# A change to a kernel

A Trainium2 kernel in Tile. Each change is traced through the code before it is run; then its result is given, and at the end why.

## The inputs

From the reference program:

~~~python
D_MODEL = 1024
BATCH = 1
SEQ = 1024
DEPTH = 1
EPS = 1e-6
A_WIDTH = 768
A_GROUPS = 4
A_GROUP_DIM = A_WIDTH // A_GROUPS
CHUNK = 128
B_PATTERNS = ((128, 1), (512, 4), (2048, 16))
B_GROUPS = len(B_PATTERNS)
B_HEADS_PER_GROUP = 4
B_HEADS = B_GROUPS * B_HEADS_PER_GROUP
B_HEAD_DIM = 64
B_QKV_WIDTH = B_HEADS * B_HEAD_DIM
B_OUT_WIDTH = B_HEADS_PER_GROUP * B_HEAD_DIM
BLOCK = 128
MEM_LEN = 256
M_HEADS = 4
M_HEAD_DIM = 128
M_WIDTH = M_HEADS * M_HEAD_DIM
N_BRANCHES = 3
REL_BUCKETS = 32
REL_MAX_DISTANCE = 2048
IN_SIZES = (A_WIDTH, A_WIDTH, A_WIDTH,
            B_QKV_WIDTH, B_QKV_WIDTH, B_QKV_WIDTH, B_OUT_WIDTH,
            M_WIDTH, M_WIDTH,
            N_BRANCHES * D_MODEL)
IN_TOTAL = sum(IN_SIZES)
_first_inputs = first_inputs
_narrow_inputs = first_inputs
SSM_GROUP = 16
SSM_GROUPS = D_MODEL // 64
SSM_WIDTH = SSM_GROUPS * SSM_GROUP
SSM_STATE = 64
DIFF_HEADS = D_MODEL // 256
DIFF_HEAD_DIM = 64
SWA_Q_HEADS = D_MODEL // 256
WINDOW = 128
def setup_inputs(seed=0):
    out = dict(first_inputs(seed))
    for name, value in second_inputs(seed + 1).items():
        if name != "x":
            out[name + "_2"] = value
    return out
def setup_inputs(seed=0):
    import zlib
    import numpy as np
    out = dict(_drawn_inputs(seed))
    spreads = {}
    factors = {'norm_gain_2': 4.228,
     'ssm_lam_re_2': 64.0,
     'ssm_lam_im_2': 13.908,
     'ssm_log_step_2': 4.008,
     'ssm_b_re_2': 3.707,
     'ssm_b_im_2': 34.595,
     'ssm_c_re_2': 3.7,
     'ssm_c_im_2': 30.508,
     'ssm_d_2': 3.159,
     'glu_w_2': 3.814,
     'glu_b_2': 8.0,
     'diff_subln_2': 8.0,
     'swa_sinks_2': 64.0}
    for name, (base, spread) in spreads.items():
        noise = np.random.default_rng([zlib.crc32(name.encode()), seed]).standard_normal(out[name].shape)
        drawn = base * np.exp(spread * noise) if base else spread * noise
        out[name] = __import__('jax').numpy.asarray(drawn.astype(out[name].dtype))
    for name, factor in factors.items():
        out[name] = (out[name] * factor).astype(out[name].dtype)
    return out
~~~

## The kernel

This version passes the check below. Parts that the changes do not touch are left out, as marked.

~~~python
import heapq
import math
from contextlib import ExitStack
import concourse.bass as bass
import concourse.tile as tile
from concourse import mybir
import concourse._compat as _compat
def _quiet(msg, *args, **kwargs):
    pass
_compat.warn_once_per_call_stack = _quiet
_compat.log.warn_once_per_call_stack = _quiet
F32 = mybir.dt.float32
F32R = mybir.dt.float32r
AF = mybir.ActivationFunctionType
OP = mybir.AluOpType
AX = mybir.AxisListType
PSUM = bass.MemoryType.PSUM
DRAM = bass.MemoryType.DRAM
P = 128
S = 1024
D = 1024
EPS = 1e-6
# ... lines 23 to 29 left out
class Ev:
    __slots__ = ("t",)
    def __init__(self, t=None):
        self.t = t
class Res:
# ... lines 35 to 38 left out
    def take(self, n):
        return max(heapq.heappop(self.free) for _ in range(n))
class Task:
    __slots__ = ("gen", "prio", "seq", "t", "te", "eng", "wait", "done", "name")
LAT = {"PE": 0.2, "ACT": 0.17, "DVE": 0.17, "POOL": 0.2, "DMA": 0.0}
def _where(name, gen):
    out = [name]
    while gen is not None and gen.gi_frame is not None:
        out.append(f"{gen.gi_code.co_name}:{gen.gi_frame.f_lineno}")
        if gen.gi_code.co_name == "acq":
            out.append(gen.gi_frame.f_locals["res"])
        gen = gen.gi_yieldfrom
    return "/".join(out)
class Sched:
    def __init__(self):
        self.clk = {"PE": 0.0, "ACT": 0.0, "DVE": 0.0, "POOL": 0.0, "DMA": 0.0, "HW": 0.0}
# ... lines 55 to 57 left out
        self.cur = None
    def spawn(self, gen, prio, name=""):
        t = Task()
        t.gen, t.prio, t.seq, t.wait, t.name = gen, prio, self.n, None, name
        t.t = self.cur.t if self.cur is not None else 0.0
        t.te, t.eng = t.t, None
        t.done = Ev()
        self.n += 1
        self.tasks.append(t)
        return t.done
    def op(self, eng, cost):
        c = self.cur
        start = max(self.clk[eng], (c.te if eng == "PE" else c.te + 0.06) if c.eng == eng else c.t)
        self.clk[eng] = c.te = start + cost
        c.t = c.te + LAT[eng]
        c.eng = eng
# ... lines 74 to 81 left out
    def run(self):
        while any(not t.name.startswith("w_") for t in self.tasks):
# ... lines 84 to 95 left out
            if isinstance(best.wait, Ev) and best.wait.t > best.t:
# ... lines 97 to 105 left out
TABLES = {AF.Exp: "e", AF.Tanh: "eg", AF.Gelu: "g", AF.Sin: "s"}
class Eng:
    def __init__(self, sched, name, eng):
        self.s, self.name, self.eng = sched, name, eng
    def __getattr__(self, fn):
        real = getattr(self.eng, fn)
        name, s = self.name, self.s
        def call(*a, **k):
            r = real(*a, **k)
            out = k["out"] if "out" in k else a[0]
            n = out.free_size()
            if name == "DVE":
                ins = [x for x in list(a[1:]) + list(k.values()) if isinstance(x, bass.AP)]
                n = max([n] + [x.free_size() for x in ins])
                sb = all(x.space == out.space for x in ins) and bass.MemoryType.PSUM not in str(out.space)
                if fn == "reciprocal":
                    c = 0.06 + 8.3e-3 * n
                elif fn in ("tensor_copy", "tensor_scalar", "memset") and sb:
                    c = 0.066 + 0.52e-3 * n
                else:
                    c = 0.066 + 1.04e-3 * n
                if fn in ("scalar_tensor_tensor", "tensor_scalar"):
                    c += 0.04
            elif name == "ACT":
                c = 0.1 + 0.83e-3 * n + (0.19 if k.get("accum_out") is not None else 0.0)
                need = TABLES.get(a[2])
                if need and s.table not in need:
                    s.table = need[0]
                    c += 1.28
            else:
                c = 0.3 + 0.164 * n if k.get("op") == OP.pow else 0.1 + (0.7e-3 if fn == "memset" else 1.0e-3) * n
            s.op(name, c)
            return r
        return call
class Kern:
    def __init__(self, tc, I, out, dbg=None):
        self.tc, self.nc, self.I, self.out, self.dbg = tc, tc.nc, I, out, dbg
        s = self.s = Sched()
        nc = self.nc
        self.A = Eng(s, "ACT", nc.scalar)
        self.V = Eng(s, "DVE", nc.vector)
        self.G = Eng(s, "POOL", nc.gpsimd)
        self.R = {"t4": Res(20), "t2": Res(6), "t1": Res(4), "mm": Res(3), "x": Res(5),
                  "raw": Res(3), "whl": Res(4), "st": Res(4), "dp": Res(0), "wp": Res(0)}
        self.nm = 0
# ... lines 151 to 154 left out
    def acq(self, res, n=1):
        r = self.R[res]
        while len(r.free) < n:
            yield lambda: len(r.free) >= n
        t = r.take(n)
        c = self.s.cur
        if t > c.t:
            c.t = t
            c.eng = None
            yield
    def rel(self, res, n=1):
        t = self.s.cur.t
        for _ in range(n):
            heapq.heappush(self.R[res].free, t)
# ... lines 169 to 171 left out
    def t4(self, dt=F32, n="t4"):
        return self.t4p.tile([P, 1024], dt, name=self._name(n), tag="t4")
    def t2(self, dt=F32, n="t2", w=512):
        return self.t2p.tile([P, w], dt, name=self._name(n), tag="t2")
    def t1(self, dt=F32, n="t1"):
        return self.t1p.tile([P, 264], dt, name=self._name(n), tag="t1")
    def ps(self, tag):
        return self.psp[tag].tile([P, 512], F32, name=self._name("ps" + tag), tag=tag)
    def pso(self):
        return self.ps("x")[:, 0:256]
    def small(self, n, name):
        return self.smp.tile([P, n], F32, name=self._name(name), tag=f"sm{n}", bufs={16: 4, 20: 3}.get(n, 6))
    def mm(self, out, lhsT, rhs, start, stop):
        self.nc.tensor.matmul(out, lhsT, rhs, start=start, stop=stop)
        n = rhs.free_size()
        m = lhsT.free_size()
        c = max(n, 64) / 2400.0 + 0.002
        if lhsT.dtype != F32R:
            c = max(4 * c, 0.16) if m > 64 else 2 * c
        self.s.op("PE", c)
    def tr(self, out, in_):
        k = in_.shape[0]
        self.nc.tensor.transpose(out, in_, self.ident[:k, :k])
        self.s.op("PE", 0.113)
    def dma(self, out, in_, kb=512, eng=None):
        (eng or self.nc.sync).dma_start(out, in_)
        c = self.s.cur
        clk = self.s.clk
        if c.eng != "DMA":
            c.te = c.t
        clk["HW"] = max(clk["HW"], c.te) + 0.47
        clk["DMA"] = max(clk["DMA"], clk["HW"] + 0.7) + kb / 352.0
        c.t = max(c.t, clk["DMA"] + 0.95)
        c.eng = "DMA"
    def hilo(self, hi, lo, src):
# ... lines 207 to 213 left out
        self.dma(dst, bass.AP(tensor=src_ap.tensor, offset=src_ap.offset + off, ap=[[0, P], [1, n]]), 64)
# ... lines 215 to 237 left out
    def w_conv(self):
        for w in self.wq:
            for g in w.grans:
# ... lines 241 to 243 left out
                hi = self.wp.tile([P, 1024], F32R, name=self._name("whi"), tag="whi")
                lo = self.wp.tile([P, 1024], F32R, name=self._name("wlo"), tag="wlo")
# ... lines 246 to 253 left out
    def unitA(self, w, xh, xl, tsl, deps, cont, prio, kdeps=None):
# ... lines 255 to 257 left out
        ps = self.ps("mm")[:, :256]
# ... lines 259 to 278 left out
                    pss.append(self.ps("mm")[:, :256])
# ... lines 280 to 297 left out
        ps = self.ps("mm")
# ... lines 299 to 315 left out
    def norm_rows(self, src, h, wrow, brow=None):
        ss = self.small(4, "nss")
        self.A.activation(h, src, AF.Square, accum_out=ss[:, 0:1])
# ... lines 319 to 326 left out
    def transpose_hilo(self, h, dst):
        for half in range(2):
            yield from self.acq("x")
            ps = self.ps("x")
            for j in range(4):
                k = half * 4 + j
# ... lines 333 to 335 left out
            oh, ol = dst(half)
            yield from self.hilo(oh, ol, psv)
            self.rel("x")
        yield
    def headnorm(self, ps, nh, hd, eps_add, mul):
        n = nh * hd
        yield from self.acq("t1")
        qn = self.t1(F32, "qn")
        st = self.small(12, "hst")
        v = qn[:, :n].rearrange("p (h d) -> p h d", h=nh)
        self.A.activation(qn[:, :n], ps, AF.Square)
        yield
        self.V.tensor_reduce(st[:, 0:nh], v, axis=AX.X, op=OP.add)
        if mul is None:
# ... lines 350 to 352 left out
        self.rstd_pow(st[:, 8:8 + nh], st[:, 4:4 + nh])
        yield
        self.V.tensor_mul(v, ps.rearrange("p (h d) -> p h d", h=nh), st[:, 8:8 + nh, None].to_broadcast([P, nh, hd]))
        self.rel("mm")
        yield
        return qn
    def headnorm_T(self, ps, nh, hd, eps_add, mul, keep=False):
        qn = yield from self.headnorm(ps, nh, hd, eps_add, mul)
        yield from self.acq("x")
        pst = self.ps("x")
        for j in range(2):
            self.tr(pst[:, j * P:(j + 1) * P], qn[:, j * P:(j + 1) * P])
        pv = pst[:, 0:256].rearrange("p (h t) -> p h t", h=2)
        if keep:
            yield
            return pv, qn
        self.rel("t1")
        yield
        return pv
    def run(self, upto=99):
        tc, nc, I = self.tc, self.nc, self.I
        with ExitStack() as ctx:
# ... lines 375 to 378 left out
            self.wp = ctx.enter_context(tc.tile_pool(name="w", bufs=4))
            self.t4p = ctx.enter_context(tc.tile_pool(name="t4", bufs=20))
            self.t2p = ctx.enter_context(tc.tile_pool(name="t2", bufs=6))
            self.t1p = ctx.enter_context(tc.tile_pool(name="t1", bufs=4))
            self.psp = {}
            for tag, n in (("mm", 3), ("x", 5)):
                self.psp[tag] = ctx.enter_context(tc.tile_pool(name="ps" + tag, bufs=n, space=PSUM))
            self.dp = ctx.enter_context(tc.tile_pool(name="dram", bufs=1, space=DRAM))
# ... lines 387 to 392 left out
    def plan(self):
        I = self.I
# ... lines 395 to 420 left out
        for th in range(2):
# ... lines 422 to 448 left out
    def main(self, upto):
        tc, nc, I, s = self.tc, self.nc, self.I, self.s
# ... lines 451 to 453 left out
        self.G.affine_select(self.ident, self.ident, pattern=[[1, P]], base=0, channel_multiplier=-1,
                             compare_op=OP.not_equal, fill=1.0)
# ... lines 456 to 469 left out
    def x_norm(self):
        I, s = self.I, self.s
# ... lines 472 to 474 left out
        evs = []
        def one(b):
# ... lines 477 to 534 left out
    def dense_b(self):
        I, s = self.I, self.s
        self.og_d = [self.dp.tile([S, 264], F32, name=f"og{g}_d") for g in range(3)]
        self.bias_ev = [Ev() for _ in range(3)]
        s.spawn(self.bias_prep(), 30, "bias_prep")
        hh, hl = self.hk()
        self.b_done = []
        for g in range(3):
            grp = Grp()
            grp.g = g
            grp.k_ev, grp.v_ev = [Ev() for _ in range(8)], [Ev() for _ in range(8)]
            grp.kalloc, grp.valloc, grp.balloc = [Ev(), Ev()], Ev(), Ev()
# ... lines 547 to 564 left out
    def bias_prep(self):
        yield self.x_started
        I = self.I
# ... lines 568 to 581 left out
        rel = oht[0:32, 400:412]
        self.dma(rel, I["rel_bias"], 2)
        yield
        row = self.t2()[0:4, 0:384]
        for g in range(3):
# ... lines 587 to 598 left out
            self.dma(rep_d[g], bass.AP(tensor=rb_d.tensor, offset=rb_d[g].offset, ap=[[384, 4], [0, P], [1, 384]]), 768)
# ... lines 600 to 602 left out
    def b_alloc(self, grp):
        g = grp.g
# ... lines 605 to 615 stand in the diff
        grp.bias = self.t4(F32, "bias").rearrange("p (h k) -> p h k", h=4)
        nk = 256 if g < 2 else P
        self.dma(grp.bias[:, :, :nk], bass.AP(tensor=self.rep_d.tensor, offset=self.rep_d[g].offset + 127,
                                              ap=[[383, P], [384 * P, 4], [1, nk]]))
        grp.balloc.t = self.s.cur.t
    def k_evac(self, grp, b, ps):
        half = b // 4
        yield grp.kalloc[half]
        pst, qn = yield from self.headnorm_T(ps, 4, 64, 0, 1.0 / 64, True)
        if b == 0:
            yield self.wqk_ev
        kT = qn[:, 0:256].rearrange("p (r t) -> p r t", r=2)
        self.A.activation(kT, pst, AF.Copy, scale=self.bwqk[:, 2:3])
# ... lines 629 to 644 stand in the diff
        yield grp.valloc
        self.A.activation(grp.V[b // 4][:, b % 4, :], ps, AF.Copy)
        self.rel("mm")
        grp.v_ev[b].t = self.s.cur.t
# ... lines 649 to 661 stand in the diff
            c0, blks = ((b - 1) * P, [b - 1, b]) if b else (0, [0])
        elif g == 1:
            c0, blks = (b // 2) * 256, ([b - 1, b] if b % 2 else [b])
        else:
            c0, blks = (b // 2) * 256, [b]
        yield grp.balloc
        yield from self.acq("t4", 2)
        sc = self.t4(F32, "sc").rearrange("p (h k) -> p h k", h=4)
        PT = self.t4(F32, "PT").rearrange("p (h k q) -> p h k q", h=4, k=2)
        yield from self.acq("t1")
        rows = self.t1(F32, "rows")
# ... lines 673 to 710 stand in the diff
            h = 2 * pr + s
            bt = grp.bias[:, h, 256 - n:256] if g < 2 else grp.bias[:, h, 0:P]
            self.V.tensor_tensor_reduce(out=sc[:, h, :n], in0=psS[:, s, u0:u0 + n], in1=bt, scale=1.0, scalar=LOW,
                                        op0=OP.add, op1=OP.max, accum_out=m[:, s:s + 1])
        self.rel("x")
        self.V.tensor_scalar(rows[:, 256 + 2 * pr:258 + 2 * pr], m, -1.0, None, op0=OP.mult)
        yield
        for s in range(2):
            h = 2 * pr + s
            self.A.activation(sc[:, h, :n], sc[:, h, :n], AF.Exp, bias=rows[:, 256 + h:257 + h],
                              accum_out=rows[:, 260 + h:261 + h])
# ... lines 722 to 758 left out
    def combine_all(self):
        evs = []
# ... lines 761 to 777 left out
    def combine_b(self, b, before):
        V, A = self.V, self.A
# ... lines 780 to 790 left out
        nm = c[:, 0:4]
# ... lines 792 to 804 left out
        V.tensor_scalar(den, den, 0.5, None, op0=OP.mult)
# ... lines 806 to 817 left out
        pst = self.ps("x")
# ... lines 819 to 827 left out
        I, V, A, cp = self.I, self.V, self.A, self.cp
# ... lines 829 to 835 left out
        self.G.affine_select(wsn, wsn, pattern=[[0, 4], [-1, P]], base=0, channel_multiplier=1, compare_op=OP.is_ge,
                             fill=0.0)
        yield
        yield from self.acq("x")
        ps = self.ps("x")
# ... lines 841 to 852 left out
        ps = self.ps("x")
# ... lines 854 to 866 left out
        ps = self.ps("x")
# ... lines 868 to 886 left out
        I, s = self.I, self.s
# ... lines 888 to 906 left out
        left = [24]
# ... lines 908 to 981 left out
        V = self.V
# ... lines 983 to 1000 left out
        ps = self.ps("x")
# ... lines 1002 to 1011 left out
        cp, I = self.cp, self.I
# ... lines 1013 to 1017 left out
        ps = self.ps("x")
# ... lines 1019 to 1026 left out
        yh, yl, done = [None] * n, [None] * n, [Ev() for _ in range(n)]
# ... lines 1028 to 1087 left out
        I, s = self.I, self.s
# ... lines 1089 to 1111 left out
        I, s = self.I, self.s
# ... lines 1113 to 1176 left out
        V, A, s = self.V, self.A, self.s
        pst = yield from self.headnorm_T(ps, 2, P, P * EPS, None)
# ... lines 1179 to 1188 left out
        psS = self.ps("x").rearrange("p (s k) -> p s k", s=2)
# ... lines 1190 to 1196 left out
        pr = self.t2(F32, "mpr").rearrange("p (s k) -> p s k", s=2)
# ... lines 1198 to 1251 left out
        I, V, A, cp = self.I, self.V, self.A, self.cp
# ... lines 1253 to 1258 left out
        rows = mt[0:40, 0:P]
# ... lines 1260 to 1264 left out
        ps = self.ps("x")
# ... lines 1266 to 1275 left out
        V.tensor_scalar(c, c, 0.5, None, op0=OP.mult)
# ... lines 1277 to 1324 left out
        V = self.V
# ... lines 1326 to 1334 left out
    def ssm_prep(self):
        I, V, A, G = self.I, self.V, self.A, self.G
        dp = self.dp
# ... lines 1338 to 1346 left out
        t2 = ta[:, 504:792].rearrange("p (c n) -> p c n", c=2)
# ... lines 1348 to 1369 left out
        mag, ang, kk, r, t0, t1 = new(), new(), new(), new(), new(), new()
# ... lines 1371 to 1377 left out
        V.tensor_scalar(kk, kk, MAGIC, None, op0=OP.add)
        V.tensor_scalar(kk, kk, MAGIC, None, op0=OP.subtract)
# ... lines 1380 to 1402 left out
        V.tensor_scalar(am1, abr, 1.0, None, op0=OP.subtract)
# ... lines 1404 to 1426 left out
        self.s.cur.t = t
# ... lines 1428 to 1449 left out
        for pr in range(8):
# ... lines 1451 to 1499 left out
        hi, lo, m_ev = {}, {}, [[Ev() for _ in range(8)] for _ in range(2)]
# ... lines 1501 to 1526 left out
    def out_proj_1(self):
        I, s, V, A = self.I, self.s, self.V, self.A
# ... lines 1529 to 1533 left out
        hi, lo, m_ev, xs, x_ev, xload = self.o1
        left = [4] * 8
        for th in range(2):
# ... lines 1537 to 1559 left out
    def finish_1(self, b, x2):
        A, V, s = self.A, self.V, self.s
# ... lines 1562 to 1564 left out
        s.cur.t = t
# ... lines 1566 to 1568 left out
        A.activation(junk, x2, AF.Square, accum_out=ss[:, 0:1])
# ... lines 1570 to 1574 left out
        evs = []
        def one(half):
# ... lines 1577 to 1585 left out
            for j in range(4):
                k = half * 4 + j
                A.activation(h[:, j * P:(j + 1) * P], ps[:, j * P:(j + 1) * P], AF.Identity,
                             scale=self.modc[:, 1, k:k + 1], bias=self.modc[:, 0, k:k + 1])
# ... lines 1590 to 1595 left out
        for half in range(2):
# ... lines 1597 to 1601 left out
    def block2(self, upto):
        I, s, V, A = self.I, self.s, self.V, self.A
        hh, hl = self.hk()
        self.y_d = [self.dp.tile([P, S], F32, name=f"y{k}_d") for k in range(6)]
        self.y_ev = [Ev() for _ in range(6)]
        if self.dbg is not None:
            for e in self.h_ev:
# ... lines 1609 to 1615 stand in the diff
            if h < 3:
# ... lines 1617 to 1620 left out
        if self.dbg is not None:
# ... lines 1622 to 1634 left out
        self.s.cur.t = t
        self.rel("t4")
    def dense_u(self):
# ... lines 1638 to 1640 left out
        U = [self.t4(F32, "U").rearrange("p (g k h) -> p g k h", g=8, k=8) for _ in range(2)]
        left = [8]
        done = Ev()
        w = self.w["u"]
        for j in range(8):
            def cont(ps, j=j):
                for i in range(2):
                    self.A.activation(U[i][:, :, 7 - j, :], ps[:, i * P:(i + 1) * P].rearrange("p (g h) -> p g h", g=8),
                                      AF.Copy)
                self.rel("mm")
                left[0] -= 1
                if left[0] == 0:
                    done.t = s.cur.t
                yield
            yield from self.unitA(w, hh, hl, slice(j, j + 8 * 127 + 1, 8), self.h_ev if j == 0 else [], cont, 20)
# ... lines 1656 to 1662 stand in the diff
        yield self.ssmp_ev
# ... lines 1664 to 1677 left out
        def win(pr):
            yield from self.acq("t1")
            wi = self.t1(F32, "wi")[:, 0:256].rearrange("p (c t) -> p c t", c=2)
            self.dma(wi, self.Win_d[:, pr], 128)
            yield
            yield from self.acq("x")
            ps = self.ps("x")[:, 0:256].rearrange("p (c t) -> p c t", c=2)
            for sx in range(2):
                for c in range(2):
                    self.mm(ps[sx * 64:(sx + 1) * 64, c, :], wi[:, c, sx * 64:(sx + 1) * 64],
                            UT[pr // 4][:, 2 * (pr % 4) + sx, :], True, True)
            self.rel("t1")
            yield
# ... lines 1691 to 1697 stand in the diff
        yield from self.acq("t2", 4)
        WoZ = []
        for i in range(2):
            z = self.t2(F32, "WoZ").rearrange("p (s c q) -> p s c q", s=2, c=2)
            G.memset(z, 0.0)
            WoZ.append(z)
        Yg = [self.t4(F32, "Yg").rearrange("p (g c) -> p g c", g=8) for _ in range(2)]
        for q in range(4):
# ... lines 1706 to 1716 left out
            for g4 in range(4):
                g = q * 4 + g4
                pr, sx = g // 2, g % 2
# ... lines 1720 to 1760 left out
        V.tensor_scalar(gb, gb, 0.5, None, op0=OP.mult)
# ... lines 1762 to 1764 left out
        V = self.V
# ... lines 1766 to 1797 left out
    def dense_glu(self):
        V, A, s = self.V, self.A, self.s
        yield self.glu_ev
        w = self.w["glu"]
        evs = []
        for e in range(2):
            left, left_ev = [2], [Ev()]
# ... lines 1805 to 1834 left out
    def diff_prep(self):
        I, V, A = self.I, self.V, self.A
# ... lines 1837 to 1857 left out
        self.lam_ev.t = self.s.cur.t
# ... lines 1859 to 1881 stand in the diff
        hh, hl = self.hk()
# ... lines 1883 to 1885 left out
        H = Grp()
# ... lines 1887 to 1893 stand in the diff
        s.spawn(self.diff_alloc(H), 25, "diff_alloc")
# ... lines 1895 to 1900 left out
        def units_k(th):
            tsl = slice(th * 512, (th + 1) * 512)
            def cont(ps):
# ... lines 1904 to 1913 stand in the diff
            for e in self.h_ev[4 * th:4 * th + 4]:
                yield e
            yield from self.unitB(wk, slice(0, P), hh, hl, tsl, [], cont, 20)
            if th:
                wk.done()
        def units_q(th):
# ... lines 1920 to 1934 stand in the diff
            yield from self.unitB(wq, slice(0, P), hh, hl, tsl, [], cont, 20)
            if th:
                wq.done()
        def units_v(bs):
            for b in bs:
                def cont(ps, b=b):
                    A.activation(H.V[b // 4][:, b % 4, :], ps, AF.Copy)
# ... lines 1942 to 1964 left out
        prev = []
        for i in range(8):
            prev.append(s.spawn(self.diff_block(H, i, prev[i - 2:i - 1] if i >= 2 else []), 22, "diff"))
    def diff_block(self, H, i, before):
        s, V, A = self.s, self.V, self.A
        h, n, th = H.h, (i + 1) * P, i // 4
# ... lines 1971 to 1973 left out
        yield H.k_ev[0]
# ... lines 1975 to 1983 stand in the diff
        def stream(sx):
            sc = pr[sx]
            for ch in range(nch):
                c0 = ch * 512
                wd = min(512, n - c0)
# ... lines 1989 to 2016 stand in the diff
        V.tensor_scalar(cf, st[:, 6:7], r[:, 1:2], self.lam[:, 3:4], op0=OP.mult, op1=OP.mult)
# ... lines 2018 to 2021 left out
        def trs(k0, nk):
# ... lines 2023 to 2028 left out
            PT = self.t2(F32, "dPT")
            A.activation(PT[:, :nk * P], pt[:, :nk * P], AF.Copy)
            self.rel("x")
            return PT
        parts = []
        for k0 in range(0, i + 1, 4):
# ... lines 2035 to 2041 stand in the diff
        yield from self.acq("x")
        psO = self.ps("x")[:, 0:P]
        for k0, nk, PT in parts:
            for k in range(nk):
                b = k0 + k
                self.mm(psO, PT[:, k * P:(k + 1) * P], H.V[b // 4][:, b % 4, (h % 2) * P:(h % 2 + 1) * P], b == 0, b == i)
# ... lines 2048 to 2055 left out
        A.activation(junk, o, AF.Square, accum_out=st[:, 11:12])
# ... lines 2057 to 2072 left out
        H.left -= 1
# ... lines 2074 to 2084 stand in the diff
        yield from self.acq("t4")
        H.z = self.t4(F32, "zd")
        w = self.w[("zd", H.h)]
        for th in range(2):
            tsl = slice(th * 512, (th + 1) * 512)
            yield from self.unitB(w, slice(0, P), hh, hl, tsl, [], self.z_evac(H.z[:, tsl], H.z_ev[th]), 20)
# ... lines 2091 to 2098 stand in the diff
        W_.valloc.t = self.s.cur.t
        yield from self.acq("t4", 1)
        W_.bias = self.t4(F32, "wbias").rearrange("p (h k) -> p h k", h=4)
        W_.sink = self.cp.tile([P, 4], F32, name="sink")
        self.bcast_row(W_.sink, I["swa_sinks_2"], 4)
        d = W_.bias[:, 3]
        G.iota(d, pattern=[[-1, 256]], base=P, channel_multiplier=1, allow_small_or_imprecise_dtypes=True)
        G.affine_select(d, d, pattern=[[-1, 256]], base=P, channel_multiplier=1, compare_op=OP.is_ge, fill=1e32)
        G.affine_select(d, d, pattern=[[1, 256]], base=-1, channel_multiplier=-1, compare_op=OP.is_ge, fill=1e32)
# ... lines 2108 to 2110 left out
        W_.balloc.t = self.s.cur.t
        for th in range(2):
# ... lines 2113 to 2115 left out
    def dense_swa(self, H3):
        s, V, A = self.s, self.V, self.A
        hh, hl = self.hk()
        W_ = Grp()
        W_.kalloc, W_.valloc, W_.balloc, W_.qalloc, W_.Q = Ev(), Ev(), Ev(), [Ev(), Ev()], {}
        W_.k_ev, W_.v_ev, W_.q_ev = [Ev(), Ev()], [Ev(), Ev()], [[Ev(), Ev()], [Ev(), Ev()]]
        W_.left = [4, 4]
        s.spawn(self.swa_alloc(W_), 25, "swa_alloc")
        w = self.w["wk"]
        for th in range(2):
            tsl = slice(th * 512, (th + 1) * 512)
            def cont(ps, th=th, tsl=tsl):
# ... lines 2128 to 2140 stand in the diff
            yield from self.unitB(w, slice(0, P), hh, hl, tsl, [], cont, 20)
        w.done()
        w = self.w["wv"]
        for th in range(2):
# ... lines 2145 to 2167 left out
        for th in range(2):
            tsl = slice(th * 512, (th + 1) * 512)
            for j in range(2):
                def cont(ps, th=th, j=j):
                    yield W_.qalloc[th]
# ... lines 2173 to 2181 stand in the diff
                    W_.q_ev[th][j].t = s.cur.t
                yield from self.unitB(wq[j], slice(0, P), hh, hl, tsl, [], cont, 20)
                if th:
                    wq[j].done()
        prev = []
        for b in range(8):
            prev.append(s.spawn(self.swa_block(W_, b, prev[b - 2:b - 1] if b >= 2 else []), 22, "swa"))
        wz = [self.w[("zw", j)] for j in range(2)]
        for th in range(2):
# ... lines 2191 to 2205 left out
    def swa_block(self, W_, b, before):
        s, V, A = self.s, self.V, self.A
        th = b // 4
        for e in before:
            yield e
        blks = [b - 1, b] if b else [0]
        nb = len(blks)
        c0, n = blks[0] * P, nb * P
# ... lines 2214 to 2223 left out
        sc = self.t4(F32, "wsc").rearrange("p (h k) -> p h k", h=4)
        PT = [self.t2(F32, "wPT").rearrange("p (h k q) -> p h k q", h=2, k=2) for _ in range(2)]
        st = self.small(20, "wst")
        def pair(kv):
# ... lines 2228 to 2236 stand in the diff
                V.tensor_tensor_reduce(out=sc[:, h, :n], in0=psS[:, sx, :n], in1=W_.bias[:, h, 256 - n:256], scale=1.0,
                                       scalar=W_.sink[:, h:h + 1], op0=OP.add, op1=OP.max, accum_out=st[:, h:h + 1])
            self.rel("x")
            V.tensor_scalar(st[:, 4 + 2 * kv:6 + 2 * kv], st[:, 2 * kv:2 * kv + 2], -1.0, None, op0=OP.mult)
            yield
            for sx in range(2):
                h = 2 * kv + sx
# ... lines 2244 to 2253 left out
        evs = [s.spawn(pair(kv), 22, "swa_pair") for kv in range(2)]
# ... lines 2255 to 2273 left out
        W_.left[th] -= 1
# ... lines 2275 to 2281 stand in the diff
        yield self.wz_ev[th, 0]
# ... lines 2283 to 2294 left out
        while th not in self.wyh:
# ... lines 2296 to 2301 left out
    def out_proj_2(self):
        I, s, V, A = self.I, self.s, self.V, self.A
# ... lines 2304 to 2308 left out
        def ysplit(kp, th):
# ... lines 2310 to 2317 left out
            if th == 0:
                hi, lo = [self.t4(F32R, "yh").rearrange("p (k t) -> p k t", k=2) for _ in range(2)]
            else:
                hi, lo = Y1[:, 0, 2 * kp:2 * kp + 2], Y1[:, 1, 2 * kp:2 * kp + 2]
# ... lines 2322 to 2339 left out
        def rows():
# ... lines 2341 to 2356 left out
        for th in range(2):
# ... lines 2358 to 2380 left out
        A, V = self.A, self.V
# ... lines 2382 to 2384 left out
        A.activation(junk, x3, AF.Square, accum_out=ss[:, 0:1])
# ... lines 2386 to 2398 left out
        self.kern, self.src, self.nk, self.ncols = kern, src, nk, ncols
        per = 1024 // ncols
        self.per = per
# ... lines 2402 to 2455 left out
~~~

## The check

Each version is built for the chip and then run in the instruction-level simulator with its race detector on. The run must end, and the outputs must be finite and agree with the reference within bounds. A version can fail by a data race, a semaphore race, a deadlock, NaN or inf, wrong values, a read of memory that it has not written, or a refusal by the build. The simulator fills memory that was never written with NaN and refuses most reads of bytes that still belong to an earlier tile. Tile gives a tile its slot at its first write; tiles of one tag take their slots in the order in which the code first writes them, while other ready work may be reordered; a deadlock over slots is found when the kernel is built.

## Change 1, to the kernel above

~~~diff
--- before.py
+++ after.py
@@ -605,11 +605,10 @@
         yield from self.acq("t4", 2)
         grp.V = [self.t4(F32, "bV").rearrange("p (b v) -> p b v", b=4) for _ in range(2)]
         grp.valloc.t = self.s.cur.t
-        grp.KA, grp.KB = [], []
+        grp.K = []
         for half in range(2):
-            yield from self.acq("t4", 4)
-            for K in (grp.KA, grp.KB):
-                K.append([self.t4(F32R, "K").rearrange("p (r t) -> p r t", r=2) for _ in range(2)])
+            yield from self.acq("t4", 2)
+            grp.K.append([self.t4(F32R, "K").rearrange("p (r t) -> p r t", r=2) for _ in range(2)])
             grp.kalloc[half].t = self.s.cur.t
         yield from self.acq("t4", 1)
         yield self.bias_ev[g]
@@ -629,16 +628,14 @@
         self.rel("x")
         yield
         c = slice(b % 4 * P, (b % 4 + 1) * P)
-        KA, KB = grp.KA[half], grp.KB[half]
         for s in range(2):
             src = kT[s * 64:(s + 1) * 64]
-            hi, lo = KA[s][0:64, :, c], KB[s][0:64, :, c]
+            K = grp.K[half][s]
+            hi, lo = K[s * 64:(s + 1) * 64, :, c], K[64 - s * 64:128 - s * 64, :, c]
             self.A.activation(hi, src, AF.Copy)
             yield
             self.V.tensor_sub(lo, src, hi.bitcast(F32))
-            self.A.activation(KA[s][64:128, :, c], src, AF.Copy)
-            yield
-            self.V.tensor_copy(KB[s][64:128, :, c], lo.bitcast(F32))
+            yield
         self.rel("t1")
         grp.k_ev[b].t = self.s.cur.t
     def v_evac(self, grp, b, ps):
@@ -649,13 +646,15 @@
     def q_chain(self, grp, b, ps):
         g = grp.g
         pst = yield from self.headnorm_T(ps, 4, 64, 64 * EPS, None)
-        yield from self.acq("t2")
-        Q2 = self.t2(F32R, "Q2").rearrange("p (h t) -> p h t", h=4)
+        yield from self.acq("t4")
+        Qt = self.t4(F32R, "Q")
+        Qh, Ql = Qt[:, 0:512].rearrange("p (h t) -> p h t", h=4), Qt[:, 512:768].rearrange("p (r t) -> p r t", r=2)
         for s in range(2):
-            src = pst[s * 64:(s + 1) * 64]
-            hi = Q2[0:64, s::2, :]
-            self.A.activation(hi, src, AF.Copy)
-            self.V.tensor_sub(Q2[64:128, s::2, :], src, hi.bitcast(F32))
+            hs = slice(s * 64, (s + 1) * 64)
+            src = pst[hs]
+            self.A.activation(Qh[hs, s::2, :], src, AF.Copy)
+            self.V.tensor_sub(Ql[hs], src, Qh[hs, s::2, :].bitcast(F32))
+            self.A.activation(Qh[64 - s * 64:128 - s * 64, s::2, :], src, AF.Copy)
         self.rel("x")
         yield
         if g == 0:
@@ -673,38 +672,37 @@
         for e in sorted(set([c0 // P, c0 // P + 1] + blks)):
             yield grp.k_ev[e]
             yield grp.v_ev[e]
-        evs = [self.s.spawn(self.q_pair(grp, b, pr, c0, blks, Q2, sc, PT, rows), 18, "q_pair") for pr in range(2)]
+        evs = [self.s.spawn(self.q_pair(grp, b, pr, c0, blks, Qh, Ql, sc, PT, rows), 18, "q_pair") for pr in range(2)]
         for e in evs:
             yield e
-        self.rel("t2")
         grp.o_left -= 1
         if grp.o_left == 0:
             self.rel("t4", 3)
-        self.rel("t4", 2)
+        self.rel("t4", 3)
         dd = self.og_d[g]
         t0, step = ((b * P, 1), (b // 2 + 512 * (b % 2), 4), (b, 8))[g]
         self.dma(bass.AP(tensor=dd.tensor, offset=dd.offset + t0 * 264, ap=[[264 * step, P], [1, 264]]), rows, 132)
         self.rel("t1")
         self.b_done.append(Ev(self.s.cur.t))
-    def q_pair(self, grp, b, pr, c0, blks, Q2, sc, PT, rows):
+    def q_pair(self, grp, b, pr, c0, blks, Qh, Ql, sc, PT, rows):
         g, nb = grp.g, len(blks)
         u0, n = blks[0] * P - c0, nb * P
         yield from self.acq("x")
         psS = self.ps("x").rearrange("p (s k) -> p s k", s=2)
         halves = sorted({c0 // 512, (c0 + 255) // 512})
         for s in range(2):
-            q = Q2[:, 2 * pr + s, :]
+            hs = slice(s * 64, (s + 1) * 64)
             for half in halves:
                 lo = max(c0, half * 512)
                 hi = min(c0 + 256, half * 512 + 512)
                 o = psS[:, s, lo - c0:hi - c0]
                 ks = slice(lo - half * 512, hi - half * 512)
-                self.mm(o, q, grp.KA[half][s][:, pr, ks], True, False)
-                self.mm(o, q, grp.KB[half][s][:, pr, ks], False, True)
+                self.mm(o, Qh[:, 2 * pr + s, :], grp.K[half][s][:, pr, ks], True, False)
+                self.mm(o, Ql[hs, pr, :], grp.K[half][s][hs, pr, ks], False, True)
         for half in halves:
             grp.s_left[half] -= 1
             if grp.s_left[half] == 0:
-                self.rel("t4", 4)
+                self.rel("t4", 2)
         yield
         m = self.small(2, "bm")
         for s in range(2):
@@ -1609,7 +1607,7 @@
                 yield e
             self.dump("h2T", (self.hTh, self.hTl))
         yield from self.acq("t4", 4)
-        self.rel("dp", 2)
+        self.rel("dp", 4)
         heads = []
         for h in range(4):
             yield from self.dense_diff(h, heads)
@@ -1656,7 +1654,7 @@
         w.done()
         self.glu_ev = Ev()
         self.zs, self.zs_ev = {}, {}
-        s.spawn(self.ssm(U, done), 26, "ssm")
+        s.spawn(self.ssm(U, done), 21, "ssm")
     def ssm(self, U, done):
         I, s, V, A, G = self.I, self.s, self.V, self.A, self.G
         yield done
@@ -1691,7 +1689,7 @@
             for c in range(2):
                 A.activation(St[c][:, pr, :], ps[:, c, :], AF.Copy)
             self.rel("x")
-        evs = [s.spawn(win(pr), 26, "win") for pr in range(8)]
+        evs = [s.spawn(win(pr), 21, "win") for pr in range(8)]
         for e in evs:
             yield e
         yield from self.scan(St, A8t)
@@ -1859,23 +1857,24 @@
     def diff_alloc(self, H):
         h = H.h
         if h == 1:
-            yield lambda: H.prev.left < 8
+            pass
         yield from self.acq("t4", 2)
         H.K = [self.t4(F32R, "dK") for _ in range(2)]
         H.kalloc.t = self.s.cur.t
-        yield from self.acq("t4", 1)
-        H.bias = self.t4(F32, "dbias")
-        self.G.iota(H.bias, pattern=[[-1, 1024]], base=896, channel_multiplier=1, allow_small_or_imprecise_dtypes=True)
-        self.G.affine_select(H.bias, H.bias, pattern=[[-1, 1024]], base=896, channel_multiplier=1,
-                             compare_op=OP.is_ge, fill=1e32)
-        yield
-        self.V.tensor_scalar(H.bias, H.bias, -(2.0 ** -(5 + h)), None, op0=OP.mult)
+        if h == 0:
+            yield from self.acq("t4", 4)
+            self.dbias = self.t4(F32, "dbias")
+            self.G.iota(self.dbias, pattern=[[1, 1024]], base=-896, channel_multiplier=-1,
+                        allow_small_or_imprecise_dtypes=True)
+            self.G.affine_select(self.dbias, self.dbias, pattern=[[-1, 1024]], base=896, channel_multiplier=1,
+                                 compare_op=OP.is_ge, fill=-1e32)
+            yield
+            self.dQh = [self.t4(F32R, "dQh").rearrange("p (s t) -> p s t", s=2) for _ in range(2)]
+            self.dQl = self.t4(F32R, "dQl").rearrange("p (h t) -> p h t", h=2)
         H.balloc.t = self.s.cur.t
         for th in range(2):
             if h:
                 yield lambda: H.prev.qleft[th] == 0
-            yield from self.acq("t4", 2)
-            H.Q[th] = [self.t4(F32R, "dQ").rearrange("p (a t) -> p a t", a=2) for _ in range(2)]
             H.qalloc[th].t = self.s.cur.t
     def dense_diff(self, h, heads):
         s, V, A = self.s, self.V, self.A
@@ -1887,7 +1886,7 @@
         H.prev = heads[-1] if heads else None
         heads.append(H)
         H.h = h
-        H.kalloc, H.balloc, H.qalloc, H.Q = Ev(), Ev(), [Ev(), Ev()], {}
+        H.kalloc, H.balloc, H.qalloc = Ev(), Ev(), [Ev(), Ev()]
         H.k_ev, H.q_ev = [Ev(), Ev()], [Ev(), Ev()]
         H.z_ev = [Ev(), Ev()]
         H.left, H.qleft = 8, [4, 4]
@@ -1904,10 +1903,10 @@
                 yield H.kalloc
                 for sx in range(2):
                     src = ps[sx * 64:(sx + 1) * 64]
-                    hi = H.K[sx][0:64, tsl]
+                    hi = H.K[sx][sx * 64:(sx + 1) * 64, tsl]
                     A.activation(hi, src, AF.Copy)
                     yield
-                    V.tensor_sub(H.K[sx][64:128, tsl], src, hi.bitcast(F32))
+                    V.tensor_sub(H.K[sx][64 - sx * 64:128 - sx * 64, tsl], src, hi.bitcast(F32))
                     yield
                 self.rel("mm")
                 H.k_ev[th].t = s.cur.t
@@ -1920,15 +1919,14 @@
             tsl = slice(th * 512, (th + 1) * 512)
             def cont(ps):
                 yield H.qalloc[th]
+                f = 2.0 ** (2 + h)
                 for sx in range(2):
-                    src = ps[sx * 64:(sx + 1) * 64]
-                    q = H.Q[th][sx]
-                    hi, lo = q[0:64, 0], q[0:64, 1]
-                    A.activation(hi, src, AF.Copy, scale=0.125)
-                    A.activation(q[64:128, 0], src, AF.Copy, scale=0.125)
+                    hs = slice(sx * 64, (sx + 1) * 64)
+                    src, q = ps[hs], self.dQh[th][:, sx]
+                    A.activation(q[hs], src, AF.Copy, scale=f)
                     yield
-                    V.scalar_tensor_tensor(lo, src, 0.125, hi.bitcast(F32), op0=OP.mult, op1=OP.subtract)
-                    V.tensor_copy(q[64:128, 1], lo.bitcast(F32))
+                    V.scalar_tensor_tensor(self.dQl[hs, th], src, f, q[hs].bitcast(F32), op0=OP.mult, op1=OP.subtract)
+                    A.activation(q[64 - sx * 64:128 - sx * 64], src, AF.Copy, scale=f)
                     yield
                 self.rel("mm")
                 H.q_ev[th].t = s.cur.t
@@ -1975,9 +1973,14 @@
         if i >= 3:
             yield H.k_ev[1]
         yield H.balloc
-        yield from self.acq("dp")
+        yield from self.acq("dp", 1 + th)
         yield from self.acq("st")
-        pr = [self.t4(F32, "dp") for _ in range(2)]
+        slope = 2.0 ** -(5 + h)
+        if th:
+            pr = [self.t4(F32, "dp") for _ in range(2)]
+        else:
+            pr = self.t4(F32, "dp")
+            pr = [pr[:, sx * 512:(sx + 1) * 512] for sx in range(2)]
         st = self.small(16, "dst")
         nch = (n + 511) // 512
         evs = []
@@ -1989,28 +1992,27 @@
                 wn = max(wd, 256)
                 yield from self.acq("x")
                 ps = self.ps("x")
-                for a in range(2):
-                    q = H.Q[th][sx][:, a, i % 4 * P:(i % 4 + 1) * P]
-                    self.mm(ps[:, :wn], q, H.K[sx][:, c0:c0 + wn], a == 0, a == 1)
+                qs, ks, hs = slice(i % 4 * P, (i % 4 + 1) * P), slice(c0, c0 + wn), slice(sx * 64, (sx + 1) * 64)
+                self.mm(ps[:, :wn], self.dQh[th][:, sx, qs], H.K[sx][:, ks], True, False)
+                self.mm(ps[:, :wn], self.dQl[hs, th, qs], H.K[sx][hs, ks], False, True)
                 yield
                 bo = 896 - i * P + c0
-                V.tensor_tensor_reduce(out=sc[:, c0:c0 + wd], in0=ps[:, :wd], in1=H.bias[:, bo:bo + wd], scale=1.0,
+                V.tensor_tensor_reduce(out=sc[:, c0:c0 + wd], in0=ps[:, :wd], in1=self.dbias[:, bo:bo + wd], scale=1.0,
                                        scalar=LOW, op0=OP.add, op1=OP.max, accum_out=st[:, 2 * sx + ch:2 * sx + ch + 1])
                 self.rel("x")
                 yield
             nm = st[:, 4 + sx:5 + sx]
             if nch == 2:
-                V.tensor_scalar(nm, st[:, 2 * sx:2 * sx + 1], st[:, 2 * sx + 1:2 * sx + 2], -1.0, op0=OP.max, op1=OP.mult)
+                V.tensor_scalar(nm, st[:, 2 * sx:2 * sx + 1], st[:, 2 * sx + 1:2 * sx + 2], -slope, op0=OP.max,
+                                op1=OP.mult)
             else:
-                V.tensor_scalar(nm, st[:, 2 * sx:2 * sx + 1], -1.0, None, op0=OP.mult)
-            yield
-            A.activation(sc[:, :n], sc[:, :n], AF.Exp, bias=nm, accum_out=st[:, 6 + sx:7 + sx])
+                V.tensor_scalar(nm, st[:, 2 * sx:2 * sx + 1], -slope, None, op0=OP.mult)
+            yield
+            A.activation(sc[:, :n], sc[:, :n], AF.Exp, scale=slope, bias=nm, accum_out=st[:, 6 + sx:7 + sx])
         evs = [s.spawn(stream(sx), 22, "stream") for sx in range(2)]
         for e in evs:
             yield e
         H.qleft[th] -= 1
-        if H.qleft[th] == 0:
-            self.rel("t4", 2)
         r, cf = st[:, 8:10], st[:, 10:11]
         V.reciprocal(r, st[:, 6:8])
         yield self.lam_ev
@@ -2035,7 +2037,7 @@
             nk = min(4, i + 1 - k0)
             PT = yield from trs(k0, nk)
             parts.append((k0, nk, PT))
-        self.rel("dp")
+        self.rel("dp", 1 + th)
         yield
         for b in range(i + 1):
             yield H.v_ev[b]
@@ -2074,11 +2076,9 @@
         if H.left == 0:
             yield
             self.spill_y(2 + h, H.z)
-            self.rel("t4", 3)
-            if h % 2:
-                self.rel("t4", 2)
+            self.rel("t4", 4 if h % 2 else 2)
             if h == 3:
-                self.rel("t4", 2)
+                self.rel("t4", 6)
                 self.rel("wp", 2)
     def dense_zd(self, H):
         hh, hl = self.hk()
@@ -2091,8 +2091,8 @@
         w.done()
     def swa_alloc(self, W_):
         I, V, G = self.I, self.V, self.G
-        yield from self.acq("t4", 4)
-        W_.K = [[self.t4(F32R, "wK") for _ in range(2)] for _ in range(2)]
+        yield from self.acq("t4", 3)
+        W_.K, W_.Kl = [self.t4(F32R, "wK") for _ in range(2)], self.t4(F32R, "wKl")
         W_.kalloc.t = self.s.cur.t
         yield from self.acq("t4", 1)
         W_.V = self.t4(F32, "wV").rearrange("p (b v) -> p b v", b=8)
@@ -2128,13 +2128,12 @@
                 yield W_.kalloc
                 for sx in range(2):
                     src = ps[sx * 64:(sx + 1) * 64]
-                    KA, KB = W_.K[sx]
-                    hi, lo = KA[0:64, tsl], KB[0:64, tsl]
+                    hs = slice(sx * 64, (sx + 1) * 64)
+                    hi = W_.K[sx][hs, tsl]
                     A.activation(hi, src, AF.Copy)
-                    A.activation(KA[64:128, tsl], src, AF.Copy)
                     yield
-                    V.tensor_sub(lo, src, hi.bitcast(F32))
-                    V.tensor_copy(KB[64:128, tsl], lo.bitcast(F32))
+                    V.tensor_sub(W_.Kl[hs, tsl], src, hi.bitcast(F32))
+                    A.activation(W_.K[sx][64 - sx * 64:128 - sx * 64, tsl], src, AF.Copy)
                     yield
                 self.rel("mm")
                 W_.k_ev[th].t = s.cur.t
@@ -2173,9 +2172,10 @@
                     for sx in range(2):
                         src = ps[sx * 64:(sx + 1) * 64]
                         q = W_.Q[th][j][:, sx]
-                        A.activation(q[0:64], src, AF.Copy, scale=0.125)
+                        hi = q[j * 64:(j + 1) * 64]
+                        A.activation(hi, src, AF.Copy, scale=0.125)
                         yield
-                        V.scalar_tensor_tensor(q[64:128], src, 0.125, q[0:64].bitcast(F32), op0=OP.mult,
+                        V.scalar_tensor_tensor(q[64 - j * 64:128 - j * 64], src, 0.125, hi.bitcast(F32), op0=OP.mult,
                                                op1=OP.subtract)
                         yield
                     self.rel("mm")
@@ -2228,9 +2228,9 @@
             yield from self.acq("x")
             psS = self.ps("x").rearrange("p (s k) -> p s k", s=2)
             for sx in range(2):
-                q = W_.Q[th][kv][:, sx, b % 4 * P:(b % 4 + 1) * P]
-                for a in range(2):
-                    self.mm(psS[:, sx, :], q, W_.K[kv][a][:, c0:c0 + 256], a == 0, a == 1)
+                q, hs = W_.Q[th][kv][:, sx, b % 4 * P:(b % 4 + 1) * P], slice(kv * 64, (kv + 1) * 64)
+                self.mm(psS[:, sx, :], q, W_.K[kv][:, c0:c0 + 256], True, False)
+                self.mm(psS[:, sx, :], q[hs], W_.Kl[hs, c0:c0 + 256], False, True)
             yield
             for sx in range(2):
                 h = 2 * kv + sx
@@ -2275,7 +2275,7 @@
         if W_.left[th] == 0:
             self.rel("t4", 2)
             if th:
-                self.rel("t4", 8)
+                self.rel("t4", 7)
         yield
         while (th, 1) not in self.wz_ev:
             yield lambda: (th, 1) in self.wz_ev
~~~

### Trace

1. The hunks in order.
 - b_alloc: KA/KB (four t4 tiles per half) become `grp.K`, two per half.
 - k_evac: hi goes to partitions s*64, lo to the other 64.
 - q_chain: Q2 (tag t2) becomes Qt (tag t4), with Qh in columns 0:512 and Ql in 512:768; releases become t4 3.
 - q_pair: one 128-row and one 64-row matmul; K release 4 to 2.
 - block2: dp 2 to 4.
 - ssm and win: priority 26 to 21.
 - diff_alloc: the h==1 wait goes; shared `dbias`, `dQh`, `dQl`.
 - diff k and q conts, diff_block and its releases: the new layout, power-of-two scales, dp 1+th.
 - swa: `W_.K` two tiles plus `Kl`; q halves placed by j; matmuls; release 8 to 7.

2. Does the b-branch product still hold? For s=1, K[half][1] has hi at 64:128 and lo at `64 - s * 64` = 0:64. `Qh[hs, s::2, :]` holds hi, and the last activation writes the same rounding of src to the other half. The first matmul over 128 rows gives qhi·khi + qhi·klo; the second, `Ql[hs, pr, :]` against `K[half][s][hs, pr, ks]`, gives qlo·khi. Only lo·lo is dropped, a product of two rounding residues. Head 2*pr+s maps to r=pr through `s::2`, matching Ql's r axis. Both 64-row blocks of K and of Qh are written before `k_ev`, or before the spawn of q_pair. The product closes.

3. Operand legality of the sub: `tensor_sub(lo, src, hi)` has src and hi both starting at s*64, and only the output elsewhere. In q_chain the inputs are PSUM and SBUF, both on hs. There is one PSUM input per instruction, and the fp32r outputs stay in SBUF. These are legal.

4. Can 64-row matmuls collide in a PSUM bank? psS is 2×256 fp32, 2 KiB, one bank. Trip s=0 issues full, then rows 0–63; s=1 issues full, then rows 64–127. The Trainium skill's PSUM page warns of different row tiles writing one bank at the same time. Between rows 0–63 and rows 64–127 there always stands a full 128-row matmul that shares rows with both, and matmuls start and complete in program order by the same skill. With two halves the order is full, T0, full, T0, full, T64, full, T64. In diff each stream has its own bank; in swa hs is fixed by kv within a bank. No disjoint row tiles are neighbours in a bank.

5. Accumulation flags: the first matmul has start True, the second start False over the same columns and the same 128 output partitions. For s=1 the start clears the bits of the bank, but s=0 has finished its sums; its data stay. With two halves each column group is completed before the next start. Good.

6. t4 count in the b branch: per group V 2, K 2×2, bias 1 = 7. `s_left` releases 2 per half, `o_left` releases 3, and each chain takes Q 1 + sc and PT 2 and releases 3 after its pairs are awaited. Balanced. Could chains holding one Q each block each other? Eight Q with 7 group tiles make 15 of 20, leaving room for sc and PT unless another group's allocation takes the rest first. The spawn order and the other holders in lines 547 to 564 are left out, so this stays a possibility and not a shown cycle.

7. Diff scale. Old: 0.125·qk − 2^-(5+h)·dist. New: f = 2^(2+h), and f·2^-(5+h) = 0.125. `dbias` is j−896−p = −dist, with −1e32 where 896+p−j < 0. At i=0, bo=896: column j=896 gives −p, and the mask keeps column ≤ p. At i=7, chunk 1, bo=512: column 512+384 is again the diagonal. `nm` is −slope·max and Exp takes scale=slope; a masked entry goes to about −1e30, which gives 0. Each chunk has a live entry in every row. Values agree.

8. Diff layout: `self.dQh[th][:, sx]` gets hi on both halves, `dQl[hs, th]` the residue, K[sx] hi on hs and lo on the other. Block i uses columns `i % 4 * P`; i=7 gives 384:512, in range of 512. The sums are as in step 2.

9. Are the shared dQh and dQl overwritten early? Head h+1's q cont does `yield H.qalloc[th]`, set only after `H.prev.qleft[th] == 0`, which falls after both streams of the four blocks have issued their matmuls. The write is then later in code order, so Tile orders it behind those reads. `dbias` is written only for h==0, before its balloc; later heads' blocks need queries that pass that same chain. This suspicion closes.

10. dp: four t4 tiles become four units. For th=0 (i≤3, n≤512) one tile serves both streams in columns 0:512 and 512:1024; for th=1 two tiles. At i=3 n is 512, the last fitting width. Acquire and release are both 1+th, all units atomically. `st` has 4 units and small(16) has bufs 4, so four blocks fit. The later uses in lines 2018 to 2028 are partly left out; the slices keep the same indexing up to n.

11. Releases for diff: K 2 per head, V 2 at odd heads; the old third tile was the bias. At h==3, 6 = the old 2 + 4 shared (dbias, two dQh, dQl). If swa draws its score tile from dp, more units could admit more tiles, but `prev[b - 2:b - 1]` caps swa at two blocks. No over-count appears.

12. Does removing the h==1 wait, with ssm at 21, lock the t4 pool? dp 4, V 2, K 2, shared 4, head 1's K 2: 14 of 20, against 13 before for head 0 alone. The heads need little more; ssm's full holdings are left out. No closed cycle can be shown.

13. swa: Q[th][j] has hi on j's half and lo on the other; K[kv] has hi on both; `q[hs]` with `Kl[hs]` adds qhi·klo. Kl is written on hs for each sx before `k_ev`. b=7 reads 768:1024, in range. Its tiles are 3+1+1, one less than before, and the release falls from 8 to 7.

14. The riskiest access is the rewrite of shared dQh between heads, closed by the qleft wait. A remaining doubt is slot pressure in t4 with unseen holders. The forecast is that the check is passed.

Verdict before the run: it passes the check (chance of passing: 75 in 100).

### Result

The version failed with a data race.

~~~text
PsumBankConflict: PSUM bank conflict (core 0): PE WRITE(psx_136_1022) and the earlier PE WRITE(psx_136_1022) both use PSUM bank 5, partitions 0-31, and nothing orders them: the earlier instruction is PE instruction #561 and engine PE is only synchronized with PE instructions through #529. PSUM collision: two Tensor Engine matmuls from different row tiles (stationary operands at SBUF partitions 0 and 64, tiling mode 64x128) write the same PSUM bank quadrant (partitions 0-127 and 0-127) without ordering. The PE array runs different row tiles of one tiling mode concurrently; on trn2 this is NRT error 1004 (PSUM_COLLISION) at 4 or more fp32 columns per matmul and silently wrong sums at 1-2 columns.
Prior Instruction I-1024 :  PE Matmult out=[dt.float32@psx_136_1022_set:[[512, 128], [1, 256]]] in=[dt.float32r@K_15_132_set:[[1024, 64], [1, 256]], dt.float32r@Q_129_976_set+512:[[1024, 64], [1, 128]]] start_tensor_calc=False stop_tensor_calc=True tile_size=(64, 128) tile_position=(0, 0) 
Current Instruction I-1026 :  PE Matmult out=[dt.float32@psx_136_1022_set+256:[[512, 128], [1, 256]]] in=[dt.float32r@K_16_133_set+65536:[[1024, 64], [1, 256]], dt.float32r@Q_129_976_set+66048:[[1024, 64], [1, 128]]] start_tensor_calc=False stop_tensor_calc=True tile_size=(64, 128) tile_position=(64, 0)  update:S[PE_49]+=22
~~~

## Trying a fix

The message names two PE writes of psx_136_1022: a 64-row matmul at partition 0 (K_15_132, I-1024) and one at partition 64 (K_16_133, columns from 256, I-1026), in bank 5. They are q_pair's second matmuls for s=0 and s=1, set off by `self.mm(o, Ql[hs, pr, :], ...)`. Step 4 relied on the full matmul between them, but queue order does not order row tiles: PE is synchronized only through #529, and the earlier write is #561. A repair must keep one row tile per bank. Making Ql 128 rows does so without touching K or the softmax: Ql gets four heads in Qt's columns 512:1024, repeated on both halves, so the second matmul adds qlo·khi and qlo·klo. swa fixes hs by kv and diff by stream, one bank each.

~~~diff
--- before.py
+++ after.py
@@ -649,10 +649,11 @@
         yield from self.acq("t4")
         Qt = self.t4(F32R, "Q")
-        Qh, Ql = Qt[:, 0:512].rearrange("p (h t) -> p h t", h=4), Qt[:, 512:768].rearrange("p (r t) -> p r t", r=2)
+        Qh, Ql = [Qt[:, i * 512:(i + 1) * 512].rearrange("p (h t) -> p h t", h=4) for i in range(2)]
         for s in range(2):
             hs = slice(s * 64, (s + 1) * 64)
             src = pst[hs]
             self.A.activation(Qh[hs, s::2, :], src, AF.Copy)
-            self.V.tensor_sub(Ql[hs], src, Qh[hs, s::2, :].bitcast(F32))
+            self.V.tensor_sub(Ql[hs, s::2, :], src, Qh[hs, s::2, :].bitcast(F32))
+            self.V.tensor_copy(Ql[64 - s * 64:128 - s * 64, s::2, :], Ql[hs, s::2, :].bitcast(F32))
             self.A.activation(Qh[64 - s * 64:128 - s * 64, s::2, :], src, AF.Copy)
         self.rel("x")
@@ -692,5 +693,4 @@
         halves = sorted({c0 // 512, (c0 + 255) // 512})
         for s in range(2):
-            hs = slice(s * 64, (s + 1) * 64)
             for half in halves:
                 lo = max(c0, half * 512)
@@ -699,5 +699,5 @@
                 ks = slice(lo - half * 512, hi - half * 512)
                 self.mm(o, Qh[:, 2 * pr + s, :], grp.K[half][s][:, pr, ks], True, False)
-                self.mm(o, Ql[hs, pr, :], grp.K[half][s][hs, pr, ks], False, True)
+                self.mm(o, Ql[:, 2 * pr + s, :], grp.K[half][s][:, pr, ks], False, True)
         for half in halves:
             grp.s_left[half] -= 1
~~~

Every score matmul of q_pair now spans 128 rows, so no two row tiles meet in its bank. Both halves of each Ql head are written before q_pair is spawned, Qt's 1024 columns hold both parts exactly, and no tile or release count changes. The sum gains lo·lo, which belongs to the full product. The added copies shift the modelled clocks and so the code order; a slot deadlock or a fault later in diff or swa, hidden until now, is the remaining risk. Chance of passing: 83 in 100.

The patched version passed the check.

The run confirms that `q_pair` now passes the check with 128-row matmuls only; the patched version was not run on a chip. The patch cures the fault: no 64-row tile is left in `q_pair`, and no wait is added. It gives up the 64-row second matmul of the b branch and adds one `tensor_copy` per `s` in `q_chain`. The smaller K stays. No other printed score bank takes 64-row matmuls at two different row positions. The try said that a repair "must keep one row tile per bank"; that is too strict, since the rule also allows two row tiles with a synchronization between them.

## Why change 1 failed

The rule comes from the Trainium skill's PSUM page: matmuls from different row tiles must not write one PSUM bank and quadrant at the same time, and software must order them. By the code a full 128-row matmul of s=1 stands between the two 64-row ones, but it adds no semaphore, and the checker did not count it as ordering them. Before the change, `Q2`, `KA` and `KB` were used over all 128 partitions, so the bank saw one row tile only.

Harm on a chip is unclear (not run). The page reports concurrent row tiles as measured to be harmful; whether the full-array matmul between these two keeps them apart is not settled by that.

The trace in hindsight. Step 4 found the place and closed it wrongly: "No disjoint row tiles are neighbours in a bank." It took program-order start and completion, with a full-array matmul in between, as enough to keep the two tiles apart. That order does not rule out overlap: the skill's TensorE page shows matmuls of different row groups starting about 4 ns apart and still completing in order. The PSUM page leaves the ordering to software, and the printed code has no wait between s=0 and s=1.

The step's distinctions for the other branches stand. A diff stream takes its own bank, and in swa `hs` is fixed by kv within a bank; the patched version leaves both as they were and passes. Step 14 ranked the dQh rewrite as riskiest and left this place out.

To carry over. When a change cuts a matmul's contraction below 128 rows, list the row tiles that write each PSUM bank and quadrant. Two different row tiles of one tiling mode that write the same bank and quadrant need a synchronization between them, and a full-row matmul issued in between did not count as one for this checker.
